# A change to a kernel

A Trainium2 kernel in raw Bass. Each change is traced through the code before it is run; then its result is given, and at the end why.

## The inputs

From the reference program:

~~~python
D_MODEL = 1024
BATCH = 1
SEQ = 512
DEPTH = 1
D_CONV = D_MODEL
CONV_A_WIDTH = 3
EXPAND = 2
D_INNER = EXPAND * D_MODEL
HEAD_DIM = 64
N_HEADS = D_INNER // HEAD_DIM
N_GROUPS = 4
D_STATE = 128
SSD_CONV_WIDTH = 4
CHUNK = 128
D_XBC = D_INNER + 2 * N_GROUPS * D_STATE
D_FF = 2816
FFN_CONV_WIDTH = 3
N_IN = 2 * D_MODEL + 3 * D_CONV + D_INNER + D_XBC + N_HEADS
EPS = 1e-5
DT_MIN = 1e-3
DT_MAX = 1e-1
HGRN_KDIM = 128
HGRN_VDIM = 128
HGRN_HEADS = D_MODEL // HGRN_KDIM
HGRN_WIDTH = HGRN_HEADS * HGRN_KDIM
GLA_CHUNK = 64
SG_CHUNK = 128
SG_GROUP_CH = 128
SG_GROUPS = D_MODEL // SG_GROUP_CH
SG_WIDTH = SG_GROUPS * SG_GROUP_CH
IN_SPLITS = (HGRN_WIDTH, HGRN_WIDTH, HGRN_WIDTH, HGRN_WIDTH, HGRN_WIDTH,
             SG_WIDTH, SG_WIDTH, SG_WIDTH, D_MODEL, D_MODEL)
IN_WIDTH = 5 * HGRN_WIDTH + 3 * SG_WIDTH + 2 * D_MODEL
RMS_EPS = 1e-6
LN_EPS = 1e-5
LB_FLOOR = 1e-20
_drawn_inputs = setup_inputs
def setup_inputs(seed=0):
    out = dict(first_inputs(seed))
    for name, value in second_inputs(seed + 1).items():
        if name != "x":
            out[name + "_2"] = value
    return out
def setup_inputs(seed=0):
    import zlib
    import numpy as np
    out = dict(_drawn_inputs(seed))
    spreads = {}
    factors = {'ssd_conv_b': 3.712,
     'd_skip': 7.921,
     'ssd_norm_w': 5.303,
     'norm_ffn_w': 3.828,
     'ffn_conv_b': 5.904,
     'gnorm_w_2': 4.373,
     'ln_w_2': 6.084,
     'ln_b_2': 30.778,
     'b_s_2': 2.825}
    for name, (base, spread) in spreads.items():
        noise = np.random.default_rng([zlib.crc32(name.encode()), seed]).standard_normal(out[name].shape)
        drawn = base * np.exp(spread * noise) if base else spread * noise
        out[name] = __import__('jax').numpy.asarray(drawn.astype(out[name].dtype))
    for name, factor in factors.items():
        out[name] = (out[name] * factor).astype(out[name].dtype)
    return out
~~~

## The kernel

This version passes the check below. Parts that the changes do not touch are left out, as marked.

~~~python
from contextlib import ExitStack
import numpy as np
import concourse.bass as bass
from concourse import mybir
P = 128
T = 512
D = 1024
KT = D // P
D_INNER = 2 * D
HEADS = 32
HEAD_DIM = 64
GROUPS = 4
D_STATE = 128
D_XBC = D_INNER + 2 * GROUPS * D_STATE
D_FF = 2816
FT = D_FF // P
NCH = T // P
EPS = 1e-5
RMS_EPS = 1e-6
LN_EPS = 1e-5
LB_FLOOR = 1e-20
RING = 4
AHEAD = 2
LEVELS = (64, 32, 16, 8, 4)
BOTTOM = 4
# ... lines 26 to 28 left out
ALU = mybir.AluOpType
ACT = mybir.ActivationFunctionType
GATE_A, GATE_S, B_A, C_A, V_A, Z, XBC = np.cumsum([0, D, D, D, D, D, D_INNER]).tolist()
DT = XBC + D_XBC
Q2, FF2, FB2, I2, GA2, U2, V2, GB2, MA2, MB2 = (D * k for k in range(10))
PARAMS = [
# ... lines 35 to 40 left out
PCOL = dict(zip([n for n, _ in PARAMS], np.cumsum([0] + [c for _, c in PARAMS]).tolist()))
NPAR = sum(c for _, c in PARAMS)
PHASES = [
# ... lines 44 to 49 left out
OWN = 2
PE_AT = {"start": [(0, 0, KT), (1, 0, KT)], 11: [(4, 0, 4)], "edge0": [(4, 4, KT)],
# ... lines 52 to 54 left out
HI_AT = {"start": (0, 1), 0: (2,), 3: (3,), 7: (4,), 10: (5,)}
EVAC_AT = {0: (0,), 1: (1,), 5: (2,), 8: (3,), "edges": (4,), "out": (5,)}
LO_AT = {"start": (0, 1), 0: (2,), 3: (3,), 7: (4,), 10: (5,)}
GATE_ACT = {8: (0,), 9: (1,), "edges": (2, 3)}
GATE_DVE = {10: (0,), "out": (1,)}
def last_head(i, hh):
    return isinstance(i, int) and i * 2 + hh == KT - 1
class Span:
    def __init__(self, n0, a0, d0, phase):
        self.n0, self.a0, self.d0 = n0, a0, d0
        self.name, self.iters, self.blocks, self.atiles, self.dtiles = phase
def spans():
    out, n, a, d = {}, 0, 0, 0
    for ph in PHASES:
        out[ph[0]] = Span(n, a, d, ph)
        n, a, d = n + ph[1] * ph[2], a + ph[1] * ph[3], d + ph[1] * ph[4]
        if ph[0] == "gla":
            n, a = n - 4, a - 4
    return out, n
ROLLED = [name for name, iters, *_ in PHASES if iters > 1 and name != PHASES[-1][0]]
SPANS, NBLK = spans()
def build(nc, x_in, wall, par_in, consts_in, masks_in, ws_in, bs_in, out):
    ctx = ExitStack()
    with ctx:
        base = [-(-nc.sbuf_base // 64) * 64]
        def place(name, shape, dtype, at):
            return nc.alloc_sbuf_tensor_at(name, shape, dtype, offset=at)
        def fixed(name, shape, dtype):
            size = int(np.prod(shape[1:])) * (1 if dtype == U8 else 4)
            at = base[0]
            base[0] += -(-size // 64) * 64
            return place(name, shape, dtype, at)
        def sem(name):
            return ctx.enter_context(nc.semaphore(name))
# ... lines 89 to 91 left out
        X = fixed("X", [P, KT, T], F32)
# ... lines 93 to 97 left out
        ident, ones, upper = cst[:, 0], cst[:, 1], cst[:, 2]
# ... lines 99 to 109 left out
        sums = fixed("sums", [P, T], F32)
        F = base[0]
        free = nc.sbuf_usable_end - F
        K = 1024
        def pcol(name, k=0):
            return par[:, PCOL[name] + k:PCOL[name] + k + 1]
        M = place("M", [P, KT, T], F32, F)
# ... lines 117 to 119 left out
        Y = place("Y", [P, 2 * KT, T], F32, F + 16 * K)
# ... lines 121 to 138 left out
        xdec = place("xdec", [P, NCH - 1, T], F32, t0 + 24 * K)
        seg = place("seg", [P, 2, T], F32, t0 + 30 * K)
        cexp = place("cexp", [P, 2, T], F32, t0 + 34 * K)
        gsum = place("gsum", [P, GROUPS, T], F32, t0 + 38 * K)
        sig_s = place("sig_s", [P, KT, T], F32, t0)
        groot = place("groot", [P, GROUPS, T], F32, t0 + 16 * K)
        y_high = place("y_high", [P, 2 * KT, T], F32R, t0 + 16 * K)
        y_low = place("y_low", [P, 2 * KT, T], F32R, act_at)
        f_high = place("f_high", [P, FT, T], F32R, F)
        f_low = place("f_low", [P, FT, T], F32R, F + 44 * K)
        h1_raw = place("h1_raw", [P, T], F32, F + 88 * K)
        h1_conv = place("h1_conv", [P, T], F32, F + 90 * K)
        h3_raw = place("h3_raw", [P, T], F32, F + 92 * K)
        root_late = place("root_late", [P, T], F32, F + 90 * K)
        norm_f = place("norm_f", [P, T], F32, F + 88 * K)
        VG = place("VG", [P, KT, T], F32, F)
        UG = place("UG", [P, KT, T], F32, F + 16 * K)
        b_high = place("b_high", [P, KT, T], F32R, F + 32 * K)
        b_low = place("b_low", [P, KT, T], F32R, F + 48 * K)
        M2 = place("M2", [P, KT, T], F32, F + 64 * K)
        vn = place("vn", [P, 2, T], F32, F + 80 * K)
        vt = place("vt", [P, 2, NCH, P], F32, F + 84 * K)
        ln_a = place("ln_a", [P, T], F32, F + 88 * K)
        ln_b = place("ln_b", [P, T], F32, F + 90 * K)
        bs_row = place("bs_row", [1, KT, P], F32, F + 92 * K)
        Ya = place("Ya", [P, KT, T], F32, F)
        SA = place("SA", [P, KT, T], F32, F + 16 * K)
        R = place("R", [P, 5, T], F32, F + 32 * K)
        Kds = [place("Kd_even", [P, 2, T], F32, F + 42 * K), place("Kd_odd", [P, 2, T], F32, tok_end)]
        Gs = [place("G_even", [P, 2, T], F32, F + 46 * K), place("G_odd", [P, 2, T], F32, F + 92 * K)]
        extra = [sums, place("extra_back", [P, T], F32, tok_end - 4 * T)]
        v_tok = place("v_tok", [P, NCH, P], F32, F + 50 * K)
        att = place("att", [P, 2, T], F32, F + 52 * K)
        XL = place("XL", [P, 4, T], F32, F + 56 * K)
# ... lines 173 to 182 left out
        n_high = place("n_high", [P, KT, T], F32R, F)
        norm_e = place("norm_e", [P, T], F32, F + 88 * K)
        assert F + 96 * K <= nc.sbuf_usable_end, (F, nc.sbuf_usable_end)
        ps = [ctx.enter_context(nc.psum_tensor(f"bank{k}", [P, T], F32)) for k in range(8)]
        accA, accD, side = ps[0:2], ps[2:4], ps[4:8]
        landed = [sem(f"landed{s}") for s in range(RING)]
        hi_done, lo_done, block_done = sem("hi_done"), sem("lo_done"), sem("block_done")
        evacA, evacD = sem("evacA"), sem("evacD")
        s_par, s_cst, s_masks, s_out = sem("s_par"), sem("s_cst"), sem("s_masks"), sem("s_out")
        s_x = [sem(f"s_x{k}") for k in range(KT // 2)]
        vstep, astep = sem("vstep"), sem("astep")
        s_init, s_fin = sem("s_init"), sem("s_fin")
        s_sq, s_stat, s_root, s_split = sem("s_sq"), sem("s_stat"), sem("s_root"), sem("s_split")
        a_used, a_split = sem("a_used"), sem("a_split")
        d_raw, d_ln, d_acum, d_exp, d_done, d_turned, d_tok = (
            sem(f"dt_{k}") for k in "raw ln acum exp done turned tok".split())
        c_ready, c_used, c_silu = sem("conv_ready"), sem("conv_used"), sem("conv_silu")
        s_turned, s_cb, s_taken = sem("ssd_turned"), sem("ssd_cb"), sem("ssd_taken")
        s_scaled, s_carry, s_pick = sem("ssd_scaled"), sem("ssd_carry"), sem("ssd_pick")
        s_seg, s_min, s_exp, s_mat, s_y, s_ytaken = (sem(f"ssd_{k}") for k in "seg min exp mat y ytaken".split())
        g_sq, g_stat, g_root, y_split, m_split = (sem(k) for k in "g_sq g_stat g_root y_split m_split".split())
        f_conv, f_silu, f_used, f_split = (sem(f"mlp_{k}") for k in "conv silu used split".split())
        s_ws = sem("s_ws")
        v_sum, v_mean, v_mu, v_sq, v_var, v_root = (sem(f"ln_{k}") for k in "sum mean mu sq var root".split())
        gs_used, vn_done, vn_turned, vt_done, s_mix, b_split = (
            sem(f"sg_{k}") for k in "gsused vn turned vt mix split".split())
        x_clear = sem("hg_clear")
        lb_a, lb_v = sem("lb_a"), sem("lb_v")
        r_used, l_ln, l_k, l_floor, v_turned, v_taken = (
            sem(f"hg_{k}") for k in "used ln k floor vturned vtaken".split())
        x_diff, x_exp, x_pair, x_mm, x_put = (sem(f"hg_{k}") for k in "diff exp pair mm put".split())
        e_diff, e_exp, e_mul, k_turned, k_taken, st_mm, st_done = (
            sem(f"hg_{k}") for k in "ediff eexp emul kturned ktaken stmm stdone".split())
        o_mm, o_sq, o_stat, o_rstd, ya_split, n_split = (
            sem(k) for k in "o_mm o_sq o_stat o_rstd ya_split n_split".split())
        block = ctx.enter_context(nc.Block())
        class Chain:
            def __init__(self, eng, s):
                self.eng, self.s, self.base, self.per, self.i, self.k = eng, s, 0, 0, 0, 0
            def __call__(self, ins):
                self.k += 1
                ins.then_inc(self.s, 1)
                self.eng.wait_ge(self.s, self.i * self.per + (self.base + self.k))
        def loop(eng, span, body, chain=None, per=0):
            rolled = span.name in ROLLED
            if chain:
                chain.base, chain.k, chain.per = chain.base + chain.k, 0, per
            if rolled:
                last = span.name == "gla"
                with eng.Fori(0, span.iters - last) as i:
                    if chain:
                        chain.i = i
                    body(i)
                if last:
                    if chain:
                        assert chain.k == per, (span.name, chain.k, per)
                        chain.i, chain.k = span.iters - 1, 0
                    body(span.iters - 1)
                if chain:
                    assert last or chain.k == per, (span.name, chain.k, per)
                    chain.base, chain.k = chain.base + (span.iters - last) * per + (chain.k if last else 0), 0
            else:
                for i in range(span.iters):
                    body(i)
            if chain:
                chain.per = chain.i = 0
        def blk(span, i, c):
            return i * span.blocks + (span.n0 + c)
        def tile_at(t, k, n=1):
            return t[:, bass.ds(k, n)] if not isinstance(k, int) else t[:, k:k + n]
        def one(t, k):
            if isinstance(k, int):
                return t[:, k]
            return t[:, bass.ds(k, 1)].rearrange("p o t -> p (o t)")
        def col(name, k):
            if isinstance(k, int):
                return pcol(name, k)
            return par[:, bass.ds(k + PCOL[name], 1)]
        @block.sync
        def _(sp):
            for k in range(0, KT, 2):
                sp.dma_start(X[:, k:k + 2], x_in.rearrange("(k p) t -> p k t", p=P)[:, k:k + 2]).then_inc(s_x[k // 2], 16)
            sp.dma_start(cst[:], consts_in).then_inc(s_cst, 16)
            sp.dma_start(par[:], par_in).then_inc(s_par, 16)
            for n in range(RING):
                sp.dma_start(raw[:, n], wall[n].rearrange("p (k c) -> p k c", k=KT)).then_inc(landed[n], 16)
            sp.dma_start(masks_f[:], masks_in).then_inc(s_masks, 16)
            def load(n, s):
                sp.wait_ge(lo_done, n + (1 - RING))
                src = wall[n] if isinstance(n, int) else wall[bass.ds(n, 1)].rearrange("o p k -> (o p) k")
                sp.dma_start(raw[:, s], src.rearrange("p (k c) -> p k c", k=KT)).then_inc(landed[s], 16)
            with sp.Fori(1, NBLK // RING) as i:
                for s in range(RING):
                    load(i * RING + s, s)
            for n in range(NBLK // RING * RING, NBLK):
                load(n, n % RING)
        @block.tensor
        def _(pe):
            pe.sem_inc(block_done, RING)
            pe.sem_inc(s_y, 2)
            def wblock(span, i, c, moving, acc, kts=range(KT), at=0, start=True, stop=True, ready=None):
                xh, xl = moving
                slot = (span.n0 + c) % RING
# ... lines 286 to 297 left out
            def freeA(span, i, t):
                pe.wait_ge(evacA, i * span.atiles + (span.a0 + t + 1))
            def freeD(span, i, t):
                pe.wait_ge(evacD, i * span.dtiles + (span.d0 + t + 1))
            def stat(n):
                pe.wait_ge(s_sq, n + 1)
                pe.matmul(side[0][:], ones, sums[:], start=True, stop=True).then_inc(s_stat, 1)
            def plainA(name, moving, ready=None):
                span = SPANS[name]
                def body(i):
                    for c in range(span.blocks):
                        freeA(span, i, c)
                        wblock(span, i, c, moving, accA[(span.a0 + c) % 2], ready=None if c else ready)
                loop(pe, span, body)
            def plainD(name, moving, ready=None):
                span = SPANS[name]
                def body(i):
                    for c in range(span.blocks):
                        freeD(span, i, c)
                        wblock(span, i, c, moving, accD[(span.d0 + c) % 2], ready=None if c else ready)
                loop(pe, span, body)
            U = (u_high, u_low)
# ... lines 320 to 338 left out
                def mm(c):
                    freeA(span, i, 10 * gg + c)
                    wblock(span, i, 10 * gg + c, U, accA[(span.a0 + 10 * gg + c) % 2])
                def turn(src, silu):
                    pe.wait_ge(c_silu, i * 12 + (6 * gg + silu + 1))
                    pe.wait_ge(s_taken, r8 + (turned[0] + 1))
                    for c in range(NCH):
                        ins = pe.transpose(side[3][:, c * P:(c + 1) * P], src[:, c * P:(c + 1) * P], ident)
                    ins.then_inc(s_turned, 1)
                    turned[0] += 1
                def seg_rows(h):
                    pe.wait_ge(s_exp, i * 32 + (16 * gg + 2 * h + 2))
                    for n, part in enumerate((acum_high, acum_low)):
                        ins = pe.matmul(side[h % 2][:], pick[:, gg, h:h + 1].to_broadcast([HEADS, P]), part[:],
                                        start=n == 0, stop=n == 1)
                    ins.then_inc(s_seg, 1)
# ... lines 355 to 395 left out
            def body(i):
                for gg in range(2):
                    ssd_group(i, gg)
            loop(pe, span, body)
            for g in range(GROUPS):
                pe.wait_ge(g_sq, g + 1)
                if g == 0:
                    pe.wait_ge(g_sq, GROUPS)
                pe.matmul(side[g][:], ones, gsum[:, g], start=True, stop=True).then_inc(g_stat, 1)
            plainA("gate_s", U)
            span = SPANS["w_s_out"]
            def body(i):
                for t in range(2):
                    freeD(span, i, t)
                    for half in range(2):
                        wblock(span, i, 2 * t + half, (y_high, y_low), accD[(span.d0 + t) % 2],
                               at=half * KT, start=half == 0, stop=half == 1,
                               ready=None if t else (y_split, half * KT))
            loop(pe, span, body)
            plainD("w_o", (m_high, m_low), (m_split, 0))
            stat(1)
            plainA("w_up", U, (s_split, KT))
            span = SPANS["w_down"]
            def body(i):
                for t in range(4):
                    freeD(span, i, t)
                    for part in range(3):
                        wblock(span, i, 3 * t + part, (f_high, f_low), accD[(span.d0 + t) % 2],
                               kts=range(KT) if part < 2 else range(3 * KT - FT, KT),
                               at=part * KT if part < 2 else FT - KT, start=part == 0, stop=part == 2,
                               ready=None if t else (f_split, part * KT if part < 2 else FT - KT))
            loop(pe, span, body)
            stat(2)
            stat(3)
            plainA("sg_v", U, (s_split, 2 * KT))
            pe.wait_ge(v_sum, 1)
            pe.matmul(side[0][:], ones, sums[:], start=True, stop=True).then_inc(v_mean, 1)
            plainA("sg_u", U)
            pe.wait_ge(v_sq, 1)
            pe.matmul(side[0][:], ones, sums[:], start=True, stop=True).then_inc(v_var, 1)
            plainA("sg_gb", U)
            span = SPANS["mb"]
            pe.wait_ge(s_ws, 32)
            def body(i):
                def mix(c):
                    j = i * 4 + c
                    pe.wait_ge(vt_done, j + 1)
                    pe.wait_ge(b_split, j + 1)
                    w = ws_t[:, j] if isinstance(j, int) else ws_t[:, bass.ds(j, 1)].rearrange("p o t -> p (o t)")
                    b = bs_row[:, j] if isinstance(j, int) else bs_row[:, bass.ds(j, 1)].rearrange("p o t -> p (o t)")
                    for n in range(NCH):
                        o = side[2][:, n * P:(n + 1) * P]
                        pe.matmul(o, vt[:, c % 2, n], w, start=True, stop=False)
                        ins = pe.matmul(o, cst[0:1, 1], b, start=False, stop=True)
                    ins.then_inc(s_mix, 1)
# ... lines 451 to 466 left out
            def body(i):
                for hh in range(2):
                    h12, h2, h1 = i * 24 + 12 * hh, i * 4 + 2 * hh, i * 2 + hh
                    def blocks_at(place):
                        for c, k0, k1 in PE_AT.get(place, ()):
                            if c < OWN or not last_head(i, hh):
                                if k0 == 0:
                                    freeA(span, i, 6 * hh + c)
                                wblock(span, i, 6 * hh + c, U, accA[(span.a0 + 6 * hh + c) % 2],
                                       kts=range(k0, k1), start=k0 == 0, stop=k1 == KT)
                    blocks_at("start")
                    def turn_values():
                        pe.wait_ge(evacA, i * 12 + (span.a0 + 6 * hh - 2 + 3))
                        pe.wait_ge(o_rstd, i * 4 + (2 * hh + 1))
                        for n in range(NCH):
                            ins = pe.transpose(side[2][:, n * P:(n + 1) * P], R[:, 3, n * P:(n + 1) * P], ident)
                        ins.then_inc(v_turned, 1)
# ... lines 484 to 523 left out
                        cs = slice(c * P, (c + 1) * P)
                        o = side[3][:, cs]
                        pe.matmul(o, v_tok[:, c], att[:, 0, cs], start=True, stop=False)
                        ins = pe.matmul(o, v_tok[:, c], att[:, 1, cs], start=False, stop=False)
                        if c > 0:
                            ins = pe.matmul(o, Sd[:, 0, c - 1], XL[:, 0, cs], start=False, stop=c == NCH - 1)
                        if c < NCH - 1:
                            ins = pe.matmul(o, Sd[:, 1, c], XL[:, 3, cs], start=False, stop=True)
                    ins.then_inc(o_mm, 1)
                    blocks_at("out")
                    pe.wait_ge(o_sq, h1 + 1)
                    pe.matmul(side[2][:], ones, head_s[:], start=True, stop=True).then_inc(o_stat, 1)
            loop(pe, span, body)
            plainD("proj_a", (ya_high, ya_low), (ya_split, 0))
            plainD("w_out", (n_high, u_low), (n_split, 0))
            stat(4)
        @block.scalar
        def _(act):
            act.sem_inc(evacA, 2)
            act.sem_inc(s_exp, 4)
            act.sem_inc(o_rstd, 1)
            link = Chain(act, astep)
            def high(n, slot, turn):
                if isinstance(n, int) and n >= NBLK:
                    return
                act.wait_ge(landed[slot], 16 * turn + 16)
                act.wait_ge(block_done, n + 1)
                act.activation(w_high[:, slot], raw[:, slot], ACT.Copy).then_inc(hi_done, 1)
            def ahead(span, i, c):
                n = span.n0 + c + AHEAD
                high(blk(span, i, c + AHEAD), n % RING, i * (span.blocks // RING) + n // RING)
            def evac(span, i, c, t, out, func=ACT.Copy, **kw):
                act.wait_ge(block_done, blk(span, i, c) + (1 + RING))
                rows = kw.pop("rows", P)
                act.activation(out, accA[(span.a0 + t) % 2][0:rows], func, **kw).then_inc(evacA, 1)
            def norm_root(n, scale, bias):
                act.wait_ge(s_stat, n + 1)
                act.activation((root if n == 0 else root_late)[:], side[0][:], ACT.Sqrt, scale=scale, bias=bias).then_inc(s_root, 1)
            for n in range(AHEAD):
                high(n, n, 0)
# ... lines 564 to 566 left out
            def body(i):
                for c in range(span.blocks):
                    j = c // 3
                    ahead(span, i, c)
                    act.wait_ge(a_used, i * 4 + (j + 1))
                    evac(span, i, c, c, stage[:, j % 2, c % 3])
# ... lines 573 to 586 left out
            def body(i):
                for c in range(span.blocks):
                    ahead(span, i, c)
                    evac(span, i, c, c, one(M, i * 4 + c), ACT.Sigmoid)
            loop(act, span, body)
            span = SPANS["w_a_out"]
            def body(i):
                for c in range(span.blocks):
                    ahead(span, i, c)
# ... lines 596 to 600 left out
                    def silu(e):
                        act.wait_ge(c_ready, e0 + (e + 1))
                        t = (Bc[:], Cc[:], xs[:, 0], xs[:, 1], xs[:, 0], xs[:, 1])[e]
                        act.activation(t, t, ACT.Silu).then_inc(c_silu, 1)
                    def head(h):
                        hh = i * 16 + (8 * gg + h)
                        act.wait_ge(s_seg, hh + 1)
                        act.wait_ge(s_y, hh + 1)
                        act.activation(cexp[:, h % 2], side[h % 2][:], ACT.Exp).then_inc(s_exp, 1)
                        act.wait_ge(s_min, hh + 1)
                        act.activation(seg[:, h % 2], seg[:, h % 2], ACT.Exp).then_inc(s_exp, 1)
# ... lines 612 to 626 left out
            def body(i):
                for c in range(span.blocks):
                    ahead(span, i, c)
                    evac(span, i, c, c, one(sig_s, i * 4 + c), ACT.Sigmoid)
            loop(act, span, body)
            def only_ahead(name):
                span = SPANS[name]
                def body(i):
                    for c in range(span.blocks):
                        ahead(span, i, c)
                loop(act, span, body)
# ... lines 638 to 641 left out
            def body(i):
                for c in range(span.blocks):
                    ahead(span, i, c)
                    j = c // 2
                    if c % 2 == 0:
                        act.wait_ge(f_used, i * 4 + (2 * j + 1))
                        evac(span, i, c, c, h1_raw[:])
                    else:
                        act.wait_ge(f_conv, i * 2 + (j + 1))
                        act.activation(h1_conv[:], h1_conv[:], ACT.Silu).then_inc(f_silu, 1)
                        act.wait_ge(f_used, i * 4 + (2 * j + 2))
                        evac(span, i, c, c, h3_raw[:])
            loop(act, span, body)
            only_ahead("w_down")
            norm_root(2, 1.0 / D, eps[:, 0:1])
            norm_root(3, 1.0 / D, eps[:, 1:2])
            act.wait_ge(lb_v, 1)
            act.activation(lbc[:, 1], lbc[:, 1], ACT.Exp).then_inc(lb_a, 1)
            act.wait_ge(lb_v, 2)
            act.activation(lbc[:, 1], lbc[:, 1], ACT.Ln).then_inc(lb_a, 1)
            act.activation(lbc[:, 2], lbc[:, 2], ACT.Ln).then_inc(lb_a, 1)
            def evac_all(name, out, func):
                span = SPANS[name]
                def body(i):
                    for c in range(span.blocks):
                        ahead(span, i, c)
                        evac(span, i, c, c, one(out, i * span.blocks + c), func)
                loop(act, span, body)
            evac_all("sg_v", VG, ACT.Gelu_apprx_tanh)
            act.wait_ge(v_mean, 1)
            act.activation(ln_a[:], side[0][:], ACT.Copy, scale=1.0 / D).then_inc(v_mu, 1)
# ... lines 673 to 676 left out
            def body(i):
                for c in range(span.blocks):
                    ahead(span, i, c)
                    act.wait_ge(gs_used, i * 4 + (c + 1))
                    evac(span, i, c, c, vn[:, c % 2], ACT.Silu)
# ... lines 682 to 719 left out
                    def aheads_at(place):
                        for c in HI_AT.get(place, ()):
                            if c < OWN or not last_head(i, hh):
                                ahead(span, i, 6 * hh + c)
# ... lines 724 to 738 left out
                    def gate_at(place):
                        for step in GATE_ACT.get(place, ()):
                            if last_head(i, hh):
                                continue
                            if step == 0:
                                act.wait_ge(evacA, i * 12 + (span.a0 + 6 * hh + 3 + 3))
                                act.wait_ge(e_mul, i * 8 + (4 * hh + 1))
                            act_gate(h2 + 2, lambda k, d: lcol(k, d, i, hh + 1), 1 - hh, step)
# ... lines 747 to 775 left out
        def _(dve):
# ... lines 777 to 783 left out
            def low(n, slot):
                if isinstance(n, int) and n >= NBLK:
                    return
                dve.wait_ge(hi_done, n + 1)
                tt(w_low[:, slot], raw[:, slot], w_high[:, slot].bitcast(F32), ALU.subtract).then_inc(lo_done, 1)
            def ahead(span, i, c):
                low(blk(span, i, c + AHEAD), (span.n0 + c + AHEAD) % RING)
            def split(value, high, lowp, done):
                link(cp(high, value))
                tt(lowp, value, high.bitcast(F32), ALU.subtract).then_inc(done, 1)
            def causal(out, x, taps, bias=None):
                if bias is None:
                    link(ts(out, x, taps[-1], None, ALU.mult))
                else:
                    link(ts(out, x, taps[-1], bias, ALU.mult, ALU.add))
                for s in range(1, len(taps)):
                    ins = stt(out[:, s:], x[:, :T - s], taps[-1 - s], out[:, s:], ALU.mult, ALU.add)
                    if s < len(taps) - 1:
                        link(ins)
                return ins
# ... lines 804 to 806 left out
            for k in range(KT):
# ... lines 808 to 811 left out
                else:
                    link(tt(norm_t[:], X[:, k], X[:, k], ALU.mult))
                    ins = tt(sums[:], sums[:], norm_t[:], ALU.add)
                    if k < KT - 1:
                        link(ins)
            ins.then_inc(s_sq, 1)
            for n in range(AHEAD):
                low(n, n)
            def normed(n, weight, src, high, lowp):
                dve.wait_ge(s_root, n + 1)
                link(dve.reciprocal(rstd[:], root[:]))
                for k in range(KT):
                    link(stt(norm_t[:], src[:, k], col(weight, k), rstd[:], ALU.mult, ALU.mult))
                    split(norm_t[:], high[:, k], lowp[:, k], s_split)
                    dve.wait_ge(s_split, n * KT + k + 1)
# ... lines 827 to 870 left out
            def body(i):
                for c in range(span.blocks):
                    ahead(span, i, c)
# ... lines 874 to 878 left out
            def body(i):
                for c in range(span.blocks):
                    ahead(span, i, c)
                    dve.wait_ge(block_done, blk(span, i, c) + (1 + RING))
                    m = one(M, i * 4 + c)
                    dve.wait_ge(evacA, 2 + span.a0)
                    tt(m, m, accD[(span.d0 + c) % 2][:], ALU.mult).then_inc(evacD, 1)
# ... lines 886 to 888 left out
            def body(i):
                for gg in range(2):
# ... lines 891 to 893 left out
                    def conv(e):
                        xt = g + (2 * KT if e == 0 else 2 * KT + GROUPS) if e < 2 else r4 + (e - 2)
                        out = (Bc[:], Cc[:], xs[:, 0], xs[:, 1], xs[:, 0], xs[:, 1])[e]
                        dve.wait_ge(evacA, i * 20 + (span.a0 + 10 * gg + e + 3))
                        taps = [col("ssd_conv_w", xt + k * (D_XBC // P)) for k in range(4)]
                        link(causal(out, raw_x[:, e % 2], taps, col("ssd_conv_b", xt)))
                        dve.sem_inc(c_used, 1)
                        dve.sem_inc(c_ready, 1)
                    def took(ins):
                        ins.then_inc(s_taken, 1)
                        taken[0] += 1
                        dve.wait_ge(s_taken, r8 + (taken[0] + 1))
                    def turned():
                        dve.wait_ge(s_turned, r8 + (taken[0] + 1))
# ... lines 908 to 934 left out
                    def take_y(j):
                        dve.wait_ge(s_y, i * 16 + (8 * gg + 2 * j + 1 + 3))
                        y = one(Y, r4 + j)
                        tt(y, y, side[2][:], ALU.add).then_inc(s_ytaken, 1)
                        dve.wait_ge(s_ytaken, r4 + (j + 2))
                        dve.wait_ge(evacA, i * 20 + (span.a0 + 10 * gg + 6 + j + 3))
# ... lines 941 to 989 left out
            def body(i):
                for c in range(span.blocks):
                    ahead(span, i, c)
                    g = i * 2 + c // 2
                    if c % 2 == 0:
                        dve.wait_ge(g_root, g + 1)
                        link(dve.reciprocal(one(groot, g), one(groot, g)))
                    for k in (2 * (c % 2), 2 * (c % 2) + 1):
                        y = one(Y, i * 8 + 4 * (c // 2) + k)
                        link(stt(y, y, col("ssd_norm_w", i * 8 + 4 * (c // 2) + k), one(groot, g), ALU.mult, ALU.mult))
            loop(dve, span, body, link, 10)
            span = SPANS["w_s_out"]
# ... lines 1002 to 1005 left out
            def body(i):
                for c in range(span.blocks):
                    ahead(span, i, c)
                    if c % 2:
                        j = i * 2 + c // 2
                        dve.wait_ge(block_done, blk(span, i, c) + (1 + RING))
                        tt(sums[:], one(sig_s, j), accD[(span.d0 + c // 2) % 2][:], ALU.mult).then_inc(evacD, 1)
                        dve.wait_ge(evacD, i * 2 + (span.d0 + c // 2 + 3))
                        link(tt(one(M, j), one(M, j), sums[:], ALU.add))
                        split(one(M, j), one(m_high, j), one(m_low, j), m_split)
                        dve.wait_ge(m_split, j + 1)
            loop(dve, span, body, link, 4)
            def residual(name, square):
                span = SPANS[name]
                per = span.blocks // span.dtiles
                def body(i):
                    for c in range(span.blocks):
                        ahead(span, i, c)
                        if c % per == per - 1:
                            t = c // per
                            j = i * span.dtiles + t
                            x = one(X, j)
                            dve.wait_ge(block_done, blk(span, i, c) + (1 + RING))
                            tt(x, x, accD[(span.d0 + t) % 2][:], ALU.add).then_inc(evacD, 1)
                            dve.wait_ge(evacD, i * span.dtiles + (span.d0 + t + 3))
                            link(tt(square[:], x, x, ALU.mult))
                            link(tt(sums[:], sums[:], square[:], ALU.add))
                link(dve.memset(sums[:], 0.0))
                loop(dve, span, body, link, 2 * span.dtiles)
                dve.sem_inc(s_sq, 1)
            residual("w_o", norm_t)
            def normed_late(n, weight, done, outs=None):
                dve.wait_ge(s_root, n + 1)
                link(dve.reciprocal(root_late[:], root_late[:]))
                for k in range(KT):
                    if outs is None:
                        link(stt(X[:, k], X[:, k], col(weight, k), root_late[:], ALU.mult, ALU.mult))
                        if n == 4 and k % 2:
                            dve.sem_inc(s_fin, 1)
                    else:
                        link(stt(norm_e[:], X[:, k], col(weight, k), root_late[:], ALU.mult, ALU.mult))
                        split(norm_e[:], outs[0][:, k], outs[1][:, k], s_split)
                        dve.wait_ge(s_split, done + k + 1)
            normed_late(1, "norm_ffn_w", KT, (u_high, u_low))
            span = SPANS["w_up"]
            dve.sem_inc(f_used, 2)
            def body(i):
                for c in range(span.blocks):
                    ahead(span, i, c)
                    j = i * 2 + c // 2
                    dve.wait_ge(evacA, i * 4 + (span.a0 + c + 3))
                    if c % 2 == 0:
                        taps = [col("ffn_conv_w", i * 2 + (k * FT + c // 2)) for k in range(3)]
                        link(causal(h1_conv[:], h1_raw[:], taps, col("ffn_conv_b", j)))
                        dve.sem_inc(f_conv, 1)
                        dve.sem_inc(f_used, 1)
                    else:
                        dve.wait_ge(f_silu, j + 1)
                        tt(h1_conv[:], h1_conv[:], h3_raw[:], ALU.mult).then_inc(f_used, 1)
                        dve.wait_ge(f_used, i * 4 + (2 * (c // 2) + 4))
                        split(h1_conv[:], one(f_high, j), one(f_low, j), f_split)
                        dve.wait_ge(f_split, j + 1)
            loop(dve, span, body, link, 8)
            residual("w_down", norm_f)
            normed_late(2, "final_norm_w", 0)
            link(tt(sums[:], X[:, 0], X[:, 0], ALU.mult))
            for k in range(1, KT):
                link(tt(norm_e[:], X[:, k], X[:, k], ALU.mult))
                link(tt(sums[:], sums[:], norm_e[:], ALU.add))
            dve.sem_inc(s_sq, 1)
            normed_late(3, "norm_w_2", 2 * KT, (u_high, u_low))
            lbr = par[:, PCOL["lower_bounds_2"]:PCOL["lower_bounds_2"] + 2 * KT]
            tt(lbc[:, 1], lbr, lbr, ALU.subtract).then_inc(lb_v, 1)
            dve.wait_ge(lb_a, 1)
            link(dve.reciprocal(lbc[:, 2], lbc[:, 1]))
            link(tt(lbc[:, 1], lbc[:, 1], lbc[:, 2], ALU.mult))
            link(tt(lbc[:, 0], lbc[:, 1], lbc[:, 1], ALU.subtract))
            link(ts(lbc[:, 1], lbc[:, 0], -1.0, 1.0, ALU.mult, ALU.add))
            ts(lbc[:, 2], lbc[:, 0], LB_FLOOR, 2.0 ** 40, ALU.max, ALU.mult).then_inc(lb_v, 1)
            dve.wait_ge(lb_a, 3)
            link(ts(lbc[:, 2], lbc[:, 2], -40.0 * float(np.log(2.0)), None, ALU.add))
            link(tt(lbc[:, 3], lbc[:, 2], lbc[:, 1], ALU.subtract))
            link(tt(lbc[:, 4], lbc[:, 1], lbc[:, 2], ALU.subtract))
            span = SPANS["sg_v"]
            link(dve.memset(sums[:], 0.0))
            def body(i):
                for c in range(span.blocks):
                    ahead(span, i, c)
                    dve.wait_ge(evacA, i * 4 + (span.a0 + c + 3))
                    link(tt(sums[:], sums[:], one(VG, i * 4 + c), ALU.add))
            loop(dve, span, body, link, 4)
            dve.sem_inc(v_sum, 1)
            dve.wait_ge(v_mu, 1)
            link(dve.memset(sums[:], 0.0))
            span = SPANS["sg_u"]
            def body(i):
                for c in range(span.blocks):
                    ahead(span, i, c)
                    v = one(VG, i * 4 + c)
                    link(tt(v, v, ln_a[:], ALU.subtract))
                    link(tt(ln_b[:], v, v, ALU.mult))
                    link(tt(sums[:], sums[:], ln_b[:], ALU.add))
            loop(dve, span, body, link, 12)
            dve.sem_inc(v_sq, 1)
            dve.wait_ge(v_root, 1)
            link(dve.reciprocal(ln_a[:], ln_a[:]))
            span = SPANS["sg_gb"]
            dve.sem_inc(gs_used, 2)
            def body(i):
                for c in range(span.blocks):
                    ahead(span, i, c)
                    v, u = one(VG, i * 4 + c), one(UG, i * 4 + c)
                    link(stt(v, v, col("ln_w_2", i * 4 + c), ln_a[:], ALU.mult, ALU.mult))
                    dve.wait_ge(evacA, i * 4 + (span.a0 + c + 3))
                    tt(u, u, vn[:, c % 2], ALU.mult).then_inc(gs_used, 1)
                    dve.wait_ge(gs_used, i * 4 + (c + 3))
# ... lines 1122 to 1124 left out
            def body(i):
                def finish(c):
                    j = i * 4 + c
                    dve.wait_ge(s_mix, j + 1)
                    link(tt(ln_b[:], one(UG, j), side[2][:], ALU.mult))
                    split(ln_b[:], one(b_high, j), one(b_low, j), b_split)
                    dve.wait_ge(b_split, j + 2)
                for c in range(span.blocks):
                    ahead(span, i, c)
                    j = i * 4 + c
                    ts(vn[:, c % 2], one(VG, j), col("ln_b_2", j), None, ALU.add).then_inc(vn_done, 1)
                    if c:
                        finish(c - 1)
# ... lines 1138 to 1141 left out
            def scale(name, dst):
                span = SPANS[name]
                def body(i):
                    for c in range(span.blocks):
                        ahead(span, i, c)
                        m = one(dst, i * 4 + c)
                        dve.wait_ge(block_done, blk(span, i, c) + (1 + RING))
                        tt(m, m, accD[(span.d0 + c) % 2][:], ALU.mult).then_inc(evacD, 1)
                loop(dve, span, body)
# ... lines 1151 to 1179 left out
            def gcol(k, d, i, hh):
                n = i * 2 + (d * KT + hh)
                return lbc[:, k, n:n + 1] if isinstance(n, int) else lbc[:, k, bass.ds(n, 1)]
            def body(i):
                for hh in range(2):
                    h12, h2, h1, h5 = i * 24 + 12 * hh, i * 4 + 2 * hh, i * 2 + hh, i * 10 + 5 * hh
                    def aheads_at(place):
                        for c in LO_AT.get(place, ()):
                            if c < OWN or not last_head(i, hh):
                                ahead(span, i, 6 * hh + c)
                    def gate_at(place):
                        for step in GATE_DVE.get(place, ()):
                            if not last_head(i, hh):
                                dve_gate(h2 + 2, i * 8 + (4 * hh + 4), lambda k, d: gcol(k, d, i, hh + 1), 1 - hh, step)
# ... lines 1194 to 1197 left out
                    Q = R[:, 2]
                    def halves(t, h):
                        return t.rearrange("p (b u t) -> p b u t", u=2, t=h)
                    def diff(n):
# ... lines 1202 to 1211 left out
                        else:
                            gb = g.rearrange("p (b t) -> p b t", t=BOTTOM)
                            link(tt(rsum[:], gb[:, :, 1], gb[:, :, 2], ALU.add))
                            stt(x.rearrange("p (b t) -> p b t", t=BOTTOM),
                                rsum[:].rearrange("p (b o) -> p b o", o=1).to_broadcast([P, T // BOTTOM, BOTTOM]),
                                -0.5, gb, ALU.mult, ALU.add).then_inc(x_diff, 1)
                    def pair(n):
                        d, lev = n // 6, n % 6
# ... lines 1220 to 1227 left out
                        else:
                            tt(x, x, Q if d == 0 else key, ALU.mult)
                            tt(XL[:, 3], XL[:, 3], key if d == 0 else Q, ALU.mult).then_inc(x_pair, 1)
                    def put(n):
                        d, lev = n // 6, n % 6
                        dve.wait_ge(x_mm, h12 + (n + 1))
                        dve.wait_ge(x_put, h12 + (n + 2))
                        dve.sem_inc(x_clear, 1)
                        at = sum(T // 2 for _ in range(lev))
                        size = T // 2 if lev < 5 else T
                        mask = masks[:, d, at:at + size]
                        if lev < 5:
                            h = LEVELS[lev]
                            a = halves(att[:, d], h)[:, :, 1 - d]
                            data = side[n % 2][:, 0:size].rearrange("p (b t) -> p b t", t=h)
                            mask = mask.rearrange("p (b t) -> p b t", t=h)
                        else:
                            a, data = att[:, d], side[n % 2][:]
                        dve.copy_predicated(a, mask, data).then_inc(x_put, 1)
                    diff(0)
                    for n in range(12):
                        if n + 1 < 12:
                            diff(n + 1)
                        pair(n)
                        if n:
                            put(n - 1)
                        aheads_at(n)
                        gate_at(n)
                        if n == 3:
                            dve.wait_ge(v_turned, h1 + 1)
                            cp(v_tok[:].rearrange("p c t -> p (c t)"), side[2][:]).then_inc(v_taken, 1)
                    put(11)
                    for d in range(2):
                        gt = G[:, d].rearrange("p (c t) -> p c t", t=P)
                        tt(XL[:, 2 * d + 1].rearrange("p (c t) -> p c t", t=P),
                           tot[:, d].rearrange("p (c o) -> p c o", o=1).to_broadcast([P, NCH, P]), gt,
                           ALU.subtract).then_inc(e_diff, 1)
                    for d in range(2):
                        a, b = (Q, Kd[:, 0]) if d == 0 else (Kd[:, 1], Q)
                        dve.wait_ge(e_exp, i * 12 + (6 * hh + 3 * d + 3))
                        tt(XL[:, 2 * d], XL[:, 2 * d], a, ALU.mult).then_inc(e_mul, 1)
                        tt(XL[:, 2 * d + 1], XL[:, 2 * d + 1], b, ALU.mult).then_inc(e_mul, 1)
                    aheads_at("edges")
                    for d in range(2):
                        dve.wait_ge(k_turned, h2 + (d + 1))
                        cp(k_tok[:].rearrange("p c t -> p (c t)"), side[2][:, 0:(NCH - 1) * P]).then_inc(k_taken, 1)
                        dve.wait_ge(st_mm, h2 + (d + 1))
                        order = (0, 1, 2) if d == 0 else (2, 1, 0)
                        for k, n in enumerate(order):
# ... lines 1277 to 1279 left out
                            else:
                                c = n if d == 0 else n + 1
                                ins = stt(Sd[:, d, n], Sd[:, d, order[k - 1]], dtot[:, d, c:c + 1], st, ALU.mult, ALU.add)
                            if k < 2:
                                link(ins)
# ... lines 1285 to 1289 left out
                    dve.wait_ge(o_rstd, i * 4 + (2 * hh + 3))
                    link(stt(head_o[:], head_o[:], col("gnorm_w_2", 0), head_s[:], ALU.mult, ALU.mult))
                    dve.wait_ge(evacA, i * 12 + (span.a0 + 6 * hh + 3))
                    link(tt(one(Ya, h1), head_o[:], R[:, 4], ALU.mult))
                    dve.sem_inc(r_used, 1)
            loop(dve, span, body, link, 42)
            for k in range(KT):
# ... lines 1297 to 1299 left out
            def body(i):
                for c in range(span.blocks):
                    ahead(span, i, c)
                    j = i * 4 + c
                    dve.wait_ge(block_done, blk(span, i, c) + (1 + RING))
                    tt(sums[:], one(SA, j), accD[(span.d0 + c) % 2][:], ALU.mult).then_inc(evacD, 1)
                    dve.wait_ge(evacD, i * 4 + (span.d0 + c + 3))
                    link(tt(sums[:], sums[:], one(M2, j), ALU.add))
                    split(sums[:], one(n_high, j), one(u_low, j), n_split)
                    dve.wait_ge(n_split, j + 1)
# ... lines 1310 to 1313 left out
        def _(pool):
            pool.wait_ge(v_sum, 1)
            pool.dma_start(ws_t[:], ws_in).then_inc(s_ws, 16)
            pool.dma_start(bs_row[:], bs_in).then_inc(s_ws, 16)
            for k in range(0, KT, 2):
                pool.wait_ge(s_fin, k // 2 + 1)
                pool.dma_start(out.rearrange("(k p) t -> p k t", p=P)[:, k:k + 2], X[:, k:k + 2]).then_inc(s_out, 16)
            pool.wait_ge(s_out, KT // 2 * 16)
def cols(v, n):
    return np.asarray(v).reshape(-1, P).T
def consts():
    i = np.arange(P)
    return np.stack([np.eye(P), np.ones((P, P)), i[:, None] <= i[None, :]], 1).astype(np.float32)
# ... lines 1327 to 1341 left out
def weight_stream(w):
    def blocks(m, columns, rows=None):
        rows = np.arange(KT * P) if rows is None else rows
        return [m[rows][:, columns].reshape(KT, P, P).transpose(1, 0, 2)]
    def cut(m, start, j, k0=0):
        return [m[k0 * P:(k0 + KT) * P, start + j * P:start + (j + 1) * P].reshape(KT, P, P).transpose(1, 0, 2)]
# ... lines 1348 to 1386 left out
def kernel(**inputs):
# ... lines 1388 to 1414 left out
    args = [nc.dram_tensor(k, a.shape, mybir.dt.from_np(a.dtype), kind="ExternalInput").ap() for k, a in arrays.items()]
    out = nc.dram_tensor("out_t", (D, T), F32, kind="ExternalOutput").ap()
# ... lines 1417 to 1420 left out
~~~

## The check

Each version is built for the chip and then run in the instruction-level simulator with its race detector on. The run must end, and the outputs must be finite and agree with the reference within bounds. A version can fail by a data race, a semaphore race, a deadlock, NaN or inf, wrong values, a read of memory that it has not written, or a refusal by the build. The simulator fills memory that was never written with NaN and refuses most reads of bytes that still belong to an earlier tile. The race detector takes semaphore waits and drains, with what follows from them, as order. Queue order serves between TensorE's matmuls and transposes, except in the row-tile case below; on another engine it does not order a compute instruction's write after an earlier compute instruction's read, whatever the distance. It also counts as data races, when nothing orders them, two engines on one PSUM bank and 32-partition quadrant, reads included; two matmuls from different row tiles of one tiling mode into one bank and quadrant; and two Pool instructions in which different Q7 cores both read or both write the same 16 partitions, the cores being counted from each operand's start partition. A wait on an engine's compute instruction covers its earlier compute instructions. Most reads of SBUF or PSUM bytes last written under another tensor's name are refused, padding included.

## Change 1, to the kernel above

~~~diff
--- before.py
+++ after.py
@@ -151,6 +151,7 @@
         h3_raw = place("h3_raw", [P, T], F32, F + 92 * K)
         root_late = place("root_late", [P, T], F32, F + 90 * K)
         norm_f = place("norm_f", [P, T], F32, F + 88 * K)
+        squares = [norm_f, place("square_odd", [P, T], F32, F + 92 * K)]
         VG = place("VG", [P, KT, T], F32, F)
         UG = place("UG", [P, KT, T], F32, F + 16 * K)
         b_high = place("b_high", [P, KT, T], F32R, F + 32 * K)
@@ -206,6 +207,7 @@
         v_sum, v_mean, v_mu, v_sq, v_var, v_root = (sem(f"ln_{k}") for k in "sum mean mu sq var root".split())
         gs_used, vn_done, vn_turned, vt_done, s_mix, b_split = (
             sem(f"sg_{k}") for k in "gsused vn turned vt mix split".split())
+        x_scaled, x_squared, x_summed = sem("x_scaled"), sem("x_squared"), sem("x_summed")
         x_clear = sem("hg_clear")
         lb_a, lb_v = sem("lb_a"), sem("lb_v")
         r_used, l_ln, l_k, l_floor, v_turned, v_taken = (
@@ -426,7 +428,13 @@
                                ready=None if t else (f_split, part * KT if part < 2 else FT - KT))
             loop(pe, span, body)
             stat(2)
-            stat(3)
+            pe.wait_ge(s_root, 3)
+            for k in range(KT):
+                pe.wait_ge(x_squared, k + 1)
+                ins = pe.matmul(side[0][:], ones, squares[k % 2][:], start=k == 0, stop=k == KT - 1)
+                if k < KT - 1:
+                    ins.then_inc(x_summed, 1)
+            ins.then_inc(s_stat, 1)
             plainA("sg_v", U, (s_split, 2 * KT))
             pe.wait_ge(v_sum, 1)
             pe.matmul(side[0][:], ones, sums[:], start=True, stop=True).then_inc(v_mean, 1)
@@ -536,7 +544,7 @@
             loop(pe, span, body)
             plainD("proj_a", (ya_high, ya_low), (ya_split, 0))
             plainD("w_out", (n_high, u_low), (n_split, 0))
-            stat(4)
+            stat(3)
         @block.scalar
         def _(act):
             act.sem_inc(evacA, 2)
@@ -654,6 +662,11 @@
             loop(act, span, body)
             only_ahead("w_down")
             norm_root(2, 1.0 / D, eps[:, 0:1])
+            for k in range(KT):
+                act.wait_ge(x_scaled, k + 1)
+                if k > 1:
+                    act.wait_ge(x_summed, k - 1)
+                act.activation(squares[k % 2][:], X[:, k], ACT.Square).then_inc(x_squared, 1)
             norm_root(3, 1.0 / D, eps[:, 1:2])
             act.wait_ge(lb_v, 1)
             act.activation(lbc[:, 1], lbc[:, 1], ACT.Exp).then_inc(lb_a, 1)
@@ -1038,7 +1051,9 @@
                 dve.wait_ge(s_root, n + 1)
                 link(dve.reciprocal(root_late[:], root_late[:]))
                 for k in range(KT):
-                    if outs is None:
+                    if n == 2:
+                        stt(X[:, k], X[:, k], col(weight, k), root_late[:], ALU.mult, ALU.mult).then_inc(x_scaled, 1)
+                    elif outs is None:
                         link(stt(X[:, k], X[:, k], col(weight, k), root_late[:], ALU.mult, ALU.mult))
                         if n == 4 and k % 2:
                             dve.sem_inc(s_fin, 1)
@@ -1068,11 +1083,6 @@
             loop(dve, span, body, link, 8)
             residual("w_down", norm_f)
             normed_late(2, "final_norm_w", 0)
-            link(tt(sums[:], X[:, 0], X[:, 0], ALU.mult))
-            for k in range(1, KT):
-                link(tt(norm_e[:], X[:, k], X[:, k], ALU.mult))
-                link(tt(sums[:], sums[:], norm_e[:], ALU.add))
-            dve.sem_inc(s_sq, 1)
             normed_late(3, "norm_w_2", 2 * KT, (u_high, u_low))
             lbr = par[:, PCOL["lower_bounds_2"]:PCOL["lower_bounds_2"] + 2 * KT]
             tt(lbc[:, 1], lbr, lbr, ALU.subtract).then_inc(lb_v, 1)
@@ -1256,8 +1266,9 @@
                         if n == 3:
                             dve.wait_ge(v_turned, h1 + 1)
                             cp(v_tok[:].rearrange("p c t -> p (c t)"), side[2][:]).then_inc(v_taken, 1)
-                    put(11)
                     for d in range(2):
+                        if d == 1:
+                            put(11)
                         gt = G[:, d].rearrange("p (c t) -> p c t", t=P)
                         tt(XL[:, 2 * d + 1].rearrange("p (c t) -> p c t", t=P),
                            tot[:, d].rearrange("p (c o) -> p c o", o=1).to_broadcast([P, NCH, P]), gt,
~~~

### Trace

1. The hunks in diff order.
 - `squares` pairs `norm_f` (F+88K) with a new `square_odd` (F+92K, 2 KiB).
 - Semaphores `x_scaled`, `x_squared` and `x_summed` are added.
 - PE: `stat(3)` becomes eight accumulating matmuls into `side[0]`.
 - PE: the closing `stat(4)` becomes `stat(3)`.
 - ACT: eight Square activations stand between `norm_root(2)` and `norm_root(3)`.
 - DVE: `normed_late(2)` scales X with an `x_scaled` increment in place of a link.
 - DVE: the square-and-sum block and its `s_sq` increment are removed.
 - DVE: `put(11)` moves between the d=0 and d=1 writes of `XL[:, 2 * d + 1]`.

2. Bytes. `norm_f` covers F+88K to F+90K, `root_late` F+90K to F+92K, and `square_odd` F+92K to F+94K. `f_low` starts at F+44K with 22 × 2 KiB, so it ends at F+88K. The assert already reserves up to F+96K, so no space is added. The three squares-related buffers are disjoint from each other.

3. Who held these bytes before? `norm_f` was DVE scratch in `residual("w_down", norm_f)`, and both of its uses there were linked. `h3_raw` was written by ACT and read by the DVE product, whose `f_used` the DVE waits for. ACT's first Square waits for `x_scaled` 1, which comes from a DVE instruction after all those waits. Both overwrites are ordered. PE then reads each buffer under the name ACT wrote.

4. Who takes the bytes afterwards? `norm_e` (F+88K) is written by `normed_late(3)` after `s_root` 4. `bs_row` (F+92K, 4 KiB per partition) is loaded after `v_sum` 1, later still. `s_root` 4 follows `s_stat` 4, carried by matmul 7, which covers PE's earlier reads. That closes reuse, and `ln_a` comes later through `v_mean`.

5. The Square ring. k=0: ACT waits `x_scaled` 1, writes `squares[0]`, and increments `x_squared` to 1; PE waits 1 and increments `x_summed` to 1. k=1 uses `squares[1]`. k=2: ACT waits `x_summed` 1, so matmul 0 has read `squares[0]`. k=4 waits 3, so matmul 2 is done. k=7 waits 6, so matmul 5 has read `squares[1]`. PE gives seven `x_summed` increments and puts `s_stat` on k=7. Each semaphore has one producer, and no wait exceeds its total.

6. Does the ring deadlock? `stat(2)` needs `s_sq` 3 from the residual. ACT then makes `s_root` 3, which releases both PE and `normed_late(2)`. The DVE issues all eight scalings without waiting on ACT. ACT waits only for matmul k-2, and PE only for Square k. The dependences run forward.

7. PSUM. After `stat(2)`, ACT reads `side[0]` in `norm_root(2)`. The new `pe.wait_ge(s_root, 3)` precedes the first new matmul, so neither a bank conflict nor an overwrite occurs. `start=k == 0` and `stop=k == KT - 1` make one group, with no other matmul between them in PE order. The PSUM page of the Trainium skill has the first matmul clear the bits and later ones accumulate, so the sum covers eight tiles. The next reader waits for `s_stat` 4. The old final read of `sums` by `stat(2)` precedes `s_root` 3, which orders the later memset in `sg_v`.

8. Semaphore numbering. `s_sq` gets 1 initially, 2 from w_o and 3 from w_down; the fourth is now the final residual's, matching `stat(3)`. `s_stat` gets 1, 2, 3, then 4 from the chain and 5 from the last `stat(3)`. `norm_root(3)` waits 4, and the fifth root waits 5. The initial stat and final ACT and DVE calls are left out, but these counts fit their unchanged numbers.

9. Removed links. Is queue order now serving for a dependency in X? The eight `stt` calls touch separate X slices, and the reciprocal before them is still linked. `normed_late(3)` reads X after `s_root` 4, which follows ACT's `x_scaled` 8 wait. ACT rewrites `root_late` after that same wait, so the DVE's eight reads of it are covered. The chain counts dynamically: top-level `k` is folded into `base` by the next `loop`, so fewer links leave no stale target.

10. Operands. Square reads fp32 SBUF and writes fp32 SBUF. The matmul takes fp32 `ones` and an fp32 [128, 512] square, filling one 2 KiB bank. Both are legal. The scaling `1.0 / D` and eps in `norm_root(3)` are unchanged, so only rounding order changes.

11. Moved `put(11)`. The d=0 write to `XL[:, 1]` now comes before the DVE's wait for `x_mm` h12+12. Trip 11 already ran `put(10)`, which waits h12+11, so matmuls for n=0 to 10 of the head are done. The question is whether the n=11 matmul reads `XL[:, 1]`. Its bottom-level operands are `x` and `XL[:, 3]`; `XL[:, 3]` is rewritten only at d=1, after `put(11)`. The slot of `x` is in left-out lines of diff and pair. A rotation over slots 0 to 2 would put n=11 in slot 2 and n=10 in slot 1; a rotation over two would be a race. The print does not decide this, and no fault is shown.

12. Other effects of the move. `put(11)` reads `side[1]` and writes `att`, neither touched by the d=0 subtraction. ACT may see `e_diff` h2+1 before `x_clear` h12+12. What ACT does on that early signal is in left-out lines. The second `e_diff` still follows `put(11)`. The DVE waits for `e_exp` only after both differences, so `put(11)` cannot be held by it; its own needs are `x_mm` and the preceding `x_put`. Increment totals per head and link count stay the same. ACT's and PE's edge lines are left out.

13. Weighing. The statistics rewrite closes on every printed edge and count. The riskiest access is the early write of `XL[:, 1]`; `dve.wait_ge(x_mm, h12 + (n + 1))` in `put(10)` closes it for all levels through 10, and keeping the d=1 write behind `put(11)` protects `XL[:, 3]`. The remaining doubt is the unseen slot of n=11. If it is slot 1, the failure would be a data race. The forecast is a pass.

Verdict before the run: it passes the check (chance of passing: 84 in 100).

### Result

The version passed the check.

## Why change 1 passed

A near version deadlocked:

~~~text
DeadlockException: Deadlock detected!
simulate(): machine quiescent with 13 timeline(s) still parked — deadlock:
  The program has branches, so an instruction said to be still to come may never run.
  Core 0: PE is stuck at I-5123 (Matmult, kernel.py:306): s_sq (Sem121) is 4 and must be >= 5. Everything found on this core that adds to it has run; DVE I-12678 (EventSemaphore, just before kernel.py:1052) is the last in program order.
[cut]
~~~

From that version to this one:

~~~diff
--- before.py
+++ after.py
@@ -545,5 +545,5 @@
             plainD("proj_a", (ya_high, ya_low), (ya_split, 0))
             plainD("w_out", (n_high, u_low), (n_split, 0))
-            stat(4)
+            stat(3)
         @block.scalar
         def _(act):
~~~

The easiest break is the renumbering of `s_sq`. `stat(n)` waits `s_sq` >= n + 1. The change deletes the block of squares after `normed_late(2, "final_norm_w", 0)` together with its `dve.sem_inc(s_sq, 1)`. Four increments remain: the opening sum of X and three residual sums, w_o, w_down and the last one. The closing statistic must therefore wait for 4, and `stat(3)` does.

The near version kept `stat(4)`. PE waited for `s_sq` >= 5 with the value at 4, and the message says everything found that adds to it had run. The rule comes from the code's own counts and the message: a wait must not exceed the increments that remain.

`s_stat` is numbered apart. The eight-matmul group gives increment 4 through its last matmul, and `stat(3)` gives 5, so the root calls keep their numbers.

The reused buffers hold through `act.wait_ge(x_summed, k - 1)`, which frees a square only after matmul k-2, and `pe.wait_ge(s_root, 3)`, which keeps PE out of `side[0]` until ACT has read it. In the head loop, the early write of `XL[:, 1]` passed the race detector. The slot used by n = 11 is chosen in left-out lines, so slot separation is only the likely reason.

On a chip. No chip run of this version is shown, and a pass in the simulator leaves that open.

The trace in hindsight. The forecast was right. Step 8 decided it: it counts `s_sq` to 4 and matches that to `stat(3)`, the very line on which the near version deadlocked. Steps 5 to 7 close the ring and the bank. Steps 11 and 12 rested on left-out lines of `diff`, `pair` and the edge code for the slot of n = 11 and for what follows the early `e_diff`; step 8 took the initial statistic and last calls as fitting. The pass settles these for the simulator: no race on `XL[:, 1]` was reported, and the counts end the run.

To carry over. When a block that increments a counting semaphore is removed, recount every later wait on that semaphore, and number separately any second semaphore that the replacement still increments.
